# A change to a kernel

A Trainium2 kernel in Tile for eight cores. Each change is traced through the code before it is run; then its result is given, and at the end why.

## The inputs

From the reference program:

~~~python
D_MODEL = 1024
BATCH = 1
SEQ = 1024
DEPTH = 1
MEM_LEN = 256
EPS = 1e-6
NEG_INF = -1e30
CONV_DIM = D_MODEL
CONV_KERNEL = 31
SSD_INNER = 2 * D_MODEL
SSD_HEAD_DIM = 64
SSD_HEADS = SSD_INNER // SSD_HEAD_DIM
SSD_GROUPS = 4
SSD_STATE = 128
SSD_CONV = 4
SSD_CHUNK = 128
SSD_XBC = SSD_INNER + 2 * SSD_GROUPS * SSD_STATE
ATTN_HEADS = 16
ATTN_KV_HEADS = 4
ATTN_HEAD_DIM = 64
ATTN_DIM = ATTN_HEADS * ATTN_HEAD_DIM
ATTN_KV_DIM = ATTN_KV_HEADS * ATTN_HEAD_DIM
ATTN_WINDOW = 128
ATTN_BLOCK = 128
REL_BUCKETS = 32
REL_MAX_DIST = 128
XATTN_HEADS = 4
XATTN_HEAD_DIM = D_MODEL // XATTN_HEADS
N_BRANCH = 3
MLP_HIDDEN = 4 * D_MODEL
OFF_CONV = 0
OFF_Z = OFF_CONV + 2 * CONV_DIM
OFF_XBC = OFF_Z + SSD_INNER
OFF_DT = OFF_XBC + SSD_XBC
OFF_Q = OFF_DT + SSD_HEADS
OFF_K = OFF_Q + ATTN_DIM
OFF_V = OFF_K + ATTN_KV_DIM
OFF_GATE = OFF_V + ATTN_KV_DIM
IN_COLS = OFF_GATE + N_BRANCH * D_MODEL
kernel_name = "hybrid_conv_ssd_swa_gated_trunk"
~~~

The reference program's inputs, by name, type and shape, before any split over the cores:

~~~text
x: bfloat16 [1, 1024, 1024]
mem: bfloat16 [1, 256, 1024]
rel_table: bfloat16 [32, 16]
norm_mix: bfloat16 [1, 1024]
w_in: bfloat16 [1, 1024, 11808]
gate_bias: bfloat16 [1, 3, 1024]
conv_dw_w: bfloat16 [1, 31, 1024]
conv_dw_b: bfloat16 [1, 1024]
conv_ln_g: bfloat16 [1, 1024]
conv_ln_b: bfloat16 [1, 1024]
w_conv_out: bfloat16 [1, 1024, 1024]
ssd_conv_w: bfloat16 [1, 4, 3072]
ssd_conv_b: bfloat16 [1, 3072]
ssd_dt_bias: bfloat16 [1, 32]
ssd_A_log: bfloat16 [1, 32]
ssd_D: bfloat16 [1, 32]
ssd_norm_g: bfloat16 [1, 2048]
w_ssd_out: bfloat16 [1, 2048, 1024]
attn_q_norm: bfloat16 [1, 64]
attn_k_norm: bfloat16 [1, 64]
attn_sinks: bfloat16 [1, 16]
w_attn_out: bfloat16 [1, 1024, 1024]
w_mix_out: bfloat16 [1, 1024, 1024]
norm_xattn: bfloat16 [1, 1024]
norm_mem: bfloat16 [1, 1024]
w_xq: bfloat16 [1, 1024, 1024]
w_xkv: bfloat16 [1, 1024, 2048]
xattn_q_norm: bfloat16 [1, 256]
xattn_k_norm: bfloat16 [1, 256]
w_xo: bfloat16 [1, 1024, 1024]
norm_mlp: bfloat16 [1, 1024]
w_mlp_up: bfloat16 [1, 1024, 4096]
w_mlp_down: bfloat16 [1, 4096, 1024]
~~~

## The kernel

This version passes the check below. Parts that the changes do not touch are left out, as marked.

~~~python
import math
import numpy as np
import concourse.bass as bass
from concourse import mybir
from concourse.kernels.custom_comms.mesh import (
    tile_mesh_allgather_device,
    tile_mesh_alltoall_device,
)
F32 = mybir.dt.float32
F16 = mybir.dt.float16
BF16 = mybir.dt.bfloat16
ACT = mybir.ActivationFunctionType
ALU = mybir.AluOpType
AX = mybir.AxisListType
PSUM = bass.MemoryType.PSUM
GROUPS = [list(range(8))]
EPS = 1e-6
NEG = -1e30
O_Z = 2048
O_XBC = 4096
O_DT = O_XBC + 3072
O_Q = O_DT + 32
O_K = O_Q + 1024
O_V = O_K + 256
O_G = O_V + 256
# ... lines 26 to 51 left out
def kernel(tc, ins, outs):
    nc = tc.nc
    out = outs[0]
    PE, V, S, G, SP = nc.tensor, nc.vector, nc.scalar, nc.gpsimd, nc.sync
    def bcast3(ap2, n):
        return ap2.unsqueeze(2).to_broadcast([ap2.shape[0], ap2.shape[1], n])
    def bmid(ap2, n):
        return ap2.unsqueeze(1).to_broadcast([ap2.shape[0], n, ap2.shape[1]])
# ... lines 60 to 62 left out
    with es:
        es.enter_context(tc.manual_schedule(engines={mybir.EngineType.SP}))
        const = es.enter_context(tc.tile_pool(name="const", bufs=1))
        arena = es.enter_context(tc.tile_pool(name="arena", bufs=1))
        psum = es.enter_context(tc.tile_pool(name="psum", bufs=2, space=PSUM))
        dram = es.enter_context(tc.tile_pool(name="dram", bufs=1, space=bass.MemoryType.DRAM))
        def mm(shape=(128, 512), dt=F32, name="mm"):
            return psum.tile(list(shape), dt, tag="mm", bufs=2, name=name)
        def tr(shape, dt=F16, name="tr"):
            return psum.tile(list(shape), dt, tag="tr", bufs=3, name=name)
        def sm(shape, dt=F32, name="sm"):
            return psum.tile(list(shape), dt, tag="sm", bufs=3, name=name)
        class Reg:
            def __init__(self, start, size):
                self.cur, self.end, self.tags = start, start + size, {}
            def t(self, shape, dt, name, bufs=1):
                if name not in self.tags:
                    nb = int(np.prod(shape[1:])) * mybir.dt.size(dt)
                    nb = (nb + 31) // 32 * 32
                    self.tags[name] = self.cur
                    self.cur += nb * bufs
                    assert self.cur <= self.end, (name, self.cur, self.end)
                return arena.tile(list(shape), dt, name=name, tag=f"{name}_{self.tags[name]}", bufs=bufs,
                                  offset=self.tags[name])
            def sub(self, size):
                r = Reg(self.cur, size)
                self.cur += size
                assert self.cur <= self.end, (self.cur, self.end)
                return r
        KB = 1024
        KEEP0, KEEP_N = 0, 26 * KB + 416
        ATT0, ATT_N = KEEP0 + KEEP_N, 23 * KB
        CON0, CON_N = ATT0 + ATT_N, 12 * KB
        SSD0, SSD_N = CON0 + CON_N, 52 * KB
        PRJ0, PRJ_N = SSD0 + SSD_N, 38 * KB + 256
        U0 = PRJ0 + PRJ_N
        keep = Reg(KEEP0, KEEP_N)
        att = Reg(ATT0, ATT_N)
        early = Reg(CON0, CON_N)
        con = Reg(CON0, CON_N)
        ssd = Reg(SSD0, SSD_N)
        prj = Reg(PRJ0, PRJ_N)
        unit_off = [U0, U0 + 16 * KB, U0 + 32 * KB, PRJ0, PRJ0 + 16 * KB, SSD0, SSD0 + 16 * KB]
        SYNC, NOSYNC = mybir.DependencyClass.Sync, mybir.DependencyClass.NoSync
        def order(later, first, kind, why):
            tc.add_manual_dep(later.ins, first.ins.name,
                              mybir.DependencyInfo(kind, mybir.DependencyReason.DATA), reason=why)
        big = []
        def big_load(dst, src):
            d = SP.dma_start(out=dst, in_=src)
            if len(big) >= 2:
                order(d, big[-2], SYNC, "few loads in flight")
            big.append(d)
        def unit(slot, src, kb=8):
            w = arena.tile([128, kb, 8192 // kb], BF16, name=f"w{slot}", tag=f"w{slot}", offset=unit_off[slot])
            srck = src.rearrange("(k p) c -> p k c", p=128)
            for h in range(2):
                hk = slice(h * kb // 2, (h + 1) * kb // 2)
                big_load(w[:, hk, :], srck[:, hk, :])
            return w
        xown = keep.t([128, 1024], BF16, "xown")
        SP.dma_start(out=xown[:], in_=ins["x"][0])
        gmix = early.t([128, 1024], BF16, "gmix")
        S.dma_start(out=gmix[:], in_=ins["norm_mix"][0:1, :].partition_broadcast(128))
        pid = SP.partition_id()
        pid2 = nc.s_assert_within(SP.snap(pid >> 1), 0, 3)
        win = ins["w_in"][0].rearrange("(k p) c -> p k c", p=128)
        wqkd = prj.t([128, 8, 260], BF16, "wqkd")
        wch = prj.t([128, 8, 768], BF16, "wch")
        wz = prj.t([128, 8, 256], BF16, "wz")
        SP.dma_start(out=wqkd[:, :, 0:128], in_=win[:, :, bass.ds(pid * 128 + O_Q, 128)])
        SP.dma_start(out=wqkd[:, :, 128:192], in_=win[:, :, bass.ds(pid2 * 64 + O_K, 64)])
        SP.dma_start(out=wqkd[:, :, 192:256], in_=win[:, :, bass.ds(pid2 * 64 + O_V, 64)])
        SP.dma_start(out=wqkd[:, :, 256:260], in_=win[:, :, bass.ds(pid * 4 + O_DT, 4)])
        SP.dma_start(out=wch[:, :, 256:512], in_=win[:, :, bass.ds(pid * 256 + O_XBC, 256)])
        id32 = const.tile([128, 128], F32, name="id32")
        V.memset(id32[:], 1.0)
        G.affine_select(out=id32[:], in_=id32[:], pattern=[[-1, 128]], compare_op=ALU.is_equal,
                        fill=0.0, base=0, channel_multiplier=1)
        id16 = const.tile([128, 128], F16, name="id16")
        V.tensor_copy(id16[:], id32[:])
        idb = const.tile([128, 128], BF16, name="idb")
        V.tensor_copy(idb[:], id32[:])
        mhalf = const.tile([128, 32], F32, name="mhalf")
        V.memset(mhalf[:], -0.5)
        def rstd_of(dst, ss, n, eps=EPS):
            w = ss.shape[-1]
            V.tensor_scalar(dst, ss, 1.0 / n, eps, ALU.mult, ALU.add)
            G.tensor_tensor(out=dst, in0=dst, in1=mhalf[:, 0:w], op=ALU.pow)
        evac_i = [0]
        def evac(dst, src):
            evac_i[0] += 1
            if evac_i[0] % 2:
                return S.copy(dst, src)
            else:
                return V.tensor_copy(dst, src)
        ss_o = keep.t([128, 32], F32, "ss_o")
        rs_o = keep.t([128, 32], F32, "rs_o")
        uTs = [prj.t([128, 8, 512], F16, f"uT{j}") for j in range(2)]
        uTo = prj.t([128, 8, 128], F16, "uTo")
        def norm_T(src, g, ss, rs, dst, reg, ev=None, pp=None):
            junk = reg.t([128, 1024], F16, "njunk")
            S.activation(junk[:], src, ACT.Square, accum_out=ss)
            rstd_of(rs, ss, 1024)
            u = reg.t([128, 1024], F16, "nu")
            for j in range(2):
                js = slice(j * 512, (j + 1) * 512)
                V.scalar_tensor_tensor(u[:, js], src[:, js], rs, g[:, js], ALU.mult, ALU.mult)
                pt = (pp or tr)([128, 4, 128], F16, name="pt")
                for k in range(4):
                    PE.transpose(pt[:, k, :], u[:, (4 * j + k) * 128:(4 * j + k + 1) * 128], id16[:])
                last = (ev or evac)(dst[:, 4 * j:4 * j + 4, :], pt[:])
            return last
        uTo_done = norm_T(xown[:], gmix[:], ss_o[:, 0:1], rs_o[:, 0:1], uTo[:], early, ev=V.tensor_copy)
# ... lines 177 to 179 left out
        kvr = keep.t([128, 8, 512], F16, "kvr")
        ccs = es.enter_context(ExitStack())
        cc = ccs.enter_context(tc.collective(
            replica_groups=GROUPS, sems=6,
            shared_outs=[uTs[0][:], uTs[1][:], recvAt[:], recvAc[:], recvB[:], kvr[:]]))
        GATHER, SWAP = "R P F -> S P R F", "R P S F -> S P R F"
        def send(i, dst, src, **kw):
            return i, cc.remote_dma_broadcast_einops(dst, src, remote_sem=cc.sems[i], **kw), dst
        def receive(x):
            cc.wait_inc(cc.sems[x[0]], x[1], acquire=[x[2]])
        xu = [send(j, uTs[j][:], uTo[:, 4 * j:4 * j + 4, :].rearrange("p a b -> p (a b)"), repeat=GATHER)
              for j in range(2)]
        for x in xu:
            receive(x)
        def uT_blk(t, k):
            return uTs[k // 4][:, t, (k % 4) * 128:(k % 4 + 1) * 128]
        def uT_half(n, k):
            return uTs[k // 4][:, 4 * n:4 * n + 4, (k % 4) * 128:(k % 4 + 1) * 128]
        sv = const.tile([128, 3, 4], BF16, name="sv")
        S.dma_start(out=sv[:, 0, :], in_=ins["ssd_dt_bias"][0:1, :].partition_broadcast(128))
        S.dma_start(out=sv[:, 1, :], in_=ins["ssd_A_log"][0:1, :].partition_broadcast(128))
        S.dma_start(out=sv[:, 2, :], in_=ins["ssd_D"][0:1, :].partition_broadcast(128))
        relt = const.tile([33, 2], BF16, name="relt")
        V.memset(relt[:], 1.0)
        S.dma_start(out=relt[0:32, :], in_=ins["rel_table"][:, :])
        onehot = early.t([33, 384], BF16, "onehot")
        oh = nc.inline_tensor(_bucket_onehot().astype(ml_dtypes.bfloat16), name="bucket_onehot")
        S.dma_start(out=onehot[:], in_=oh[:, :])
        sink = const.tile([128, 2], BF16, name="sink")
        S.dma_start(out=sink[:], in_=ins["attn_sinks"][0:1, :].partition_broadcast(128))
        vrow = const.tile([128, 128], BF16, name="vrow")
# ... lines 211 to 214 left out
        S.dma_start(out=vrow[50:52, :], in_=ins["xattn_q_norm"][0].rearrange("(a c) -> a c", a=2))
        S.dma_start(out=vrow[52:54, :], in_=ins["xattn_k_norm"][0].rearrange("(a c) -> a c", a=2))
        S.dma_start(out=vrow[0:31, :], in_=ins["conv_dw_w"][0])
        S.dma_start(out=vrow[31:32, :], in_=ins["conv_dw_b"][0:1, :])
        scw = ins["ssd_conv_w"][0]
        for b in range(2):
            d = SP.dma_start(out=vrow[32 + 4 * b:36 + 4 * b, :], in_=scw[:, bass.ds(pid * 256 + b * 128, 128)])
            if b == 0:
                order(d, uTo_done, SYNC, "the gather of uT goes first")
        SP.dma_start(out=vrow[40:44, :], in_=scw[:, bass.ds(pid2 * 128 + 2048, 128)])
        SP.dma_start(out=vrow[44:48, :], in_=scw[:, bass.ds(pid2 * 128 + 2560, 128)])
        scb = ins["ssd_conv_b"]
        SP.dma_start(out=vrow[56:58, :], in_=scb[0, bass.ds(pid * 256, 256)].rearrange("(a c) -> a c", a=2))
        SP.dma_start(out=vrow[58:59, :], in_=scb[0:1, bass.ds(pid2 * 128 + 2048, 128)])
        SP.dma_start(out=vrow[59:60, :], in_=scb[0:1, bass.ds(pid2 * 128 + 2560, 128)])
        SP.dma_start(out=vrow[54:56, :],
                     in_=ins["ssd_norm_g"][0, bass.ds(pid * 256, 256)].rearrange("(a c) -> a c", a=2))
        SP.dma_start(out=wch[:, :, 512:640], in_=win[:, :, bass.ds(pid2 * 128 + (O_XBC + 2048), 128)])
        SP.dma_start(out=wch[:, :, 640:768], in_=win[:, :, bass.ds(pid2 * 128 + (O_XBC + 2560), 128)])
        SP.dma_start(out=wz[:], in_=win[:, :, bass.ds(pid * 256 + O_Z, 256)])
        SP.dma_start(out=wch[:, :, 0:128], in_=win[:, :, bass.ds(pid * 128, 128)])
        SP.dma_start(out=wch[:, :, 128:256], in_=win[:, :, bass.ds(pid * 128 + 1024, 128)])
        flag = const.tile([128, 2], F32, name="flag")
        fl = nc.inline_tensor(
            np.array([[1.0, 0.0]] * 4 + [[0.0, 1.0]] * 4, np.float32), name="kv_flag")
        SP.dma_start(out=flag[:], in_=fl[bass.ds(pid, 1), :].partition_broadcast(128))
        vrow2 = const.tile([40, 128], BF16, name="vrow2")
        SP.dma_start(out=vrow2[0:24, :], in_=ins["gate_bias"][0].rearrange("i (j c) -> (i j) c", c=128))
        SP.dma_start(out=vrow2[24:32, :], in_=ins["norm_xattn"][0].rearrange("(j c) -> j c", c=128))
        SP.dma_start(out=vrow2[32:40, :], in_=ins["norm_mlp"][0].rearrange("(j c) -> j c", c=128))
        tri32 = const.tile([128, 128], F32, name="tri32")
        V.memset(tri32[:], 1.0)
        G.affine_select(out=tri32[:], in_=tri32[:], pattern=[[1, 128]], compare_op=ALU.is_ge,
                        fill=0.0, base=0, channel_multiplier=-1)
        nmask = const.tile([128, 128], F32, name="nmask")
        V.tensor_scalar(nmask[:], tri32[:], 1.0, -NEG, ALU.subtract, ALU.mult)
        jm = const.tile([128, 128], BF16, name="jm")
        V.memset(jm[:], 1.0)
        G.affine_select(out=jm[:], in_=jm[:], pattern=[[1, 128]], compare_op=ALU.is_equal,
                        fill=0.0, base=-127, channel_multiplier=1)
        colz = const.tile([128, 1], F32, name="colz")
        V.memset(colz[:], 1.0)
        V.memset(colz[0:1, :], 0.0)
        lnq = const.tile([128, 1], F32, name="lnq")
        V.memset(lnq[:], math.log(0.25))
        onec = const.tile([128, 1], F32, name="onec")
        V.memset(onec[:], 1.0)
        sv32 = const.tile([128, 3, 4], F32, name="sv32")
        V.tensor_copy(sv32[:], sv[:])
        aexp = const.tile([128, 4], F32, name="aexp")
# ... lines 265 to 268 left out
        dtr = const.tile([128, 8, 4], F32, name="dtr")
        ssq = const.tile([128, 8, 3], F32, name="ssq")
        rsq = const.tile([128, 8, 3], F32, name="rsq")
        row_mm = []
        row_ps = {}
        def row_part(t, ks):
            if t not in row_ps:
                row_ps[t] = (mm, sm)[t % 2]((128, 260), name="prow")
            for k in ks:
                m_ = PE.matmul(row_ps[t][:], lhsT=uT_blk(t, k), rhs=wqkd[:, k, :], start=k == 0, stop=k == 7)
            row_mm.append(m_)
# ... lines 280 to 296 left out
        pv = const.tile([128, 64], F32, name="pv")
        V.tensor_copy(pv[:], pv_ps[:])
        ggk = const.tile([128, 1], F32, name="ggk")
        V.scalar_tensor_tensor(ggk[:], pv[:, 48:49], 0.125, pv[:, 49:50], ALU.mult, ALU.mult)
        id2 = const.tile([128, 128], BF16, name="id2")
        V.tensor_scalar(id2[:], idb[:], 2.0, None, ALU.mult)
        ones16 = const.tile([128, 1], BF16, name="ones16")
        V.memset(ones16[:], 1.0)
        xgg = const.tile([128, 2], F32, name="xgg")
# ... lines 306 to 311 left out
        rvd = dram.tile([2, 384], BF16, name="rvd")
        SP.dma_start(out=rvd[:], in_=rv[:])
        tb = att.t([128, 2, 256], BF16, "tb")
        rvd_ap = rvd[:]
        for h in range(2):
            han = bass.AP(rvd_ap.tensor, rvd_ap.offset + h * 384, [[1, 128], [1, 256]])
            with nc.allow_non_contiguous_dma(reason="hankel band"):
                SP.dma_start(out=tb[:, h, :], in_=han)
        wg = [unit(i, ins["w_in"][0][:, O_G + i * 1024:O_G + (i + 1) * 1024]) for i in range(2)]
        V.tensor_copy(tb[:, :, 0], sink[:])
        tb0 = att.t([128, 2, 256], BF16, "tb0")
        V.tensor_copy(tb0[:], tb[:])
        V.memset(tb0[:, :, 1:128], NEG)
        dtf = dtr[:].rearrange("p c h -> p (c h)")
        nab = const.tile([128, 32], F32, name="nab")
# ... lines 327 to 329 left out
        dtv = const.tile([128, 32], F32, name="dtv")
        V.scalar_tensor_tensor(dtv[:], dtf, 0.0, nab[:], ALU.max, ALU.add)
        da = const.tile([128, 32], F32, name="da")
# ... lines 333 to 336 left out
        one32 = const.tile([128, 128], F32, name="one32")
# ... lines 338 to 340 left out
        cs = const.tile([128, 2, 32], F32, name="cs")
        V.tensor_copy(cs[:], cs_ps[:])
        ncs = const.tile([128, 32], F32, name="ncs")
# ... lines 344 to 348 left out
        csd = dram.tile([32, 128], F32, name="csd")
        G.dma_start(out=csd[:], in_=csT[:])
        csb = arena.tile([128, 32, 128], F32, name="csb", tag="csb", offset=unit_off[2])
# ... lines 352 to 358 left out
        ecs = const.tile([128, 32], F32, name="ecs")
        S.activation(ecs[:], cs[:, 0, :], ACT.Exp, bias=lnq[:])
        cdec = const.tile([128, 32], F32, name="cdec")
        S.activation(cdec[:], cs[:, 1, :], ACT.Exp)
        dte = const.tile([128, 32], F32, name="dte")
        V.tensor_tensor(out=dte[:], in0=cs[:, 1, :], in1=cs[:, 0, :], op=ALU.subtract)
        S.activation(dte[:], dte[:], ACT.Exp)
        s1 = const.tile([128, 32], F32, name="s1")
        V.tensor_scalar(s1[:], dtv[:], 1.0 / 32, None, ALU.mult)
        s2 = const.tile([128, 32], F32, name="s2")
        V.tensor_tensor(out=s2[:], in0=s1[:], in1=dte[:], op=ALU.mult)
# ... lines 370 to 385 left out
            pk = tr([128, 128], F32, name="pk")
            PE.transpose(pk[:], kn[:], id32[:])
            V.tensor_scalar(kT[:, b * 128:(b + 1) * 128], pk[:], ggk[:], None, ALU.mult)
        def attn_block(b):
            lg = sm([128, 2, 256], F32, name="lg")
            tbx = tb0 if b == 0 else tb
            PE.matmul(lg[:].rearrange("p a b -> p (a b)"), lhsT=jm[:],
                      rhs=tbx[:].rearrange("p a b -> p (a b)"), start=True, stop=True)
            lo = 128 if b == 0 else 1
            for h in range(2):
                PE.matmul(lg[:, h, lo:256], lhsT=qT[:, h, b * 128:(b + 1) * 128],
                          rhs=kT[:, (b - 1) * 128 + lo:(b + 1) * 128],
                          start=False, stop=True, skip_group_check=True)
            nmx = att.t([128, 2], F32, "nmx", bufs=3)
            V.tensor_reduce(nmx[:], lg[:], AX.X, ALU.max, negate=True)
            pr = att.t([128, 2, 256], F16, "pr", bufs=2)
            sums = att.t([128, 2], F32, "sums", bufs=3)
            for h in range(2):
                S.activation(pr[:, h, :], lg[:, h, :], ACT.Exp, bias=nmx[:, h:h + 1],
                             accum_out=sums[:, h:h + 1])
            V.reciprocal(sums[:], sums[:])
            pt = tr([128, 4, 128], F16, name="ptp")
            for h in range(2):
                for kb in range(2):
                    PE.transpose(pt[:, h * 2 + kb, :], pr[:, h, kb * 128:(kb + 1) * 128], id16[:])
            pT = att.t([128, 4, 128], F16, "pT", bufs=2)
            evac(pT[:], pt[:])
            o = sm([128, 2, 64], F32, name="o")
            for h in range(2):
                if b > 0:
                    PE.matmul(o[:, h, :], lhsT=pT[:, h * 2, :], rhs=vz[:, b - 1, :], start=True, stop=False)
                PE.matmul(o[:, h, :], lhsT=pT[:, h * 2 + 1, :], rhs=vv[:, b, :], start=b == 0, stop=True)
            on = att.t([128, 128], F16, "on", bufs=2)
            V.tensor_tensor(out=on[:].rearrange("p (h d) -> p h d", h=2), in0=o[:],
                            in1=bcast3(sums[:], 64), op=ALU.mult)
            po = tr([128, 128], F16, name="po")
            PE.transpose(po[:], on[:], id16[:])
            evac(sendAt[:, b, :], po[:])
# ... lines 424 to 426 left out
        x_at = send(2, recvAt[:], sendAt[:], rearrange=SWAP)
        def proj_ch(m, n):
            ps = mm(name="pch")
            for k in range(8):
                PE.matmul(ps[:], lhsT=wch[:, k, m * 128:(m + 1) * 128], rhs=uT_half(n, k),
                          start=k == 0, stop=k == 7)
            return ps
# ... lines 434 to 445 left out
        def conv4(m, n):
            ps = mm(name="pc4")
            for k in range(4):
                PE.matmul(ps[:], lhsT=d4[:, m * 4 + k, :], rhs=xbp[:, m, n * 512 + k:n * 512 + k + 512],
                          start=k == 0, stop=False)
            PE.matmul(ps[:], lhsT=vrow[:], rhs=idb[:, 56 + m:57 + m].to_broadcast([128, 512]),
                      start=False, stop=True)
            th = ssd.t([128, 512], F32, "th", bufs=2)
            S.activation(th[:], ps[:], ACT.Tanh, scale=0.5)
            V.scalar_tensor_tensor(xbc[:, m, n * 512:(n + 1) * 512], th[:], 1.0, ps[:],
                                   ALU.add, ALU.mult)
        def proj_z(t):
            ps = mm((128, 256), name="pz")
            for k in range(8):
                PE.matmul(ps[:], lhsT=uT_blk(t, k), rhs=wz[:, k, :], start=k == 0, stop=k == 7)
            th = ssd.t([128, 256], F32, "thz", bufs=2)
            S.activation(th[:], ps[:], ACT.Tanh, scale=0.5)
            V.scalar_tensor_tensor(zs[:, t, :], th[:], 1.0, ps[:], ALU.add, ALU.mult)
        sendB = ssd.t([128, 8, 258], F16, "sendB")
        ssy = ssd.t([128, 8], F32, "ssy")
        half = const.tile([128, 8], F32, name="half")
        G.memset(half[:], 0.5)
        st = ssd.t([128, 256], F32, "st")
        state = [None]
        def h4(ap):
            return ap.rearrange("p (h d) -> p h d", h=4)
        def ssd_chunk(c):
            sl = slice(c * 128, (c + 1) * 128)
            c4 = slice(c * 4, c * 4 + 4)
            dc = ssd.t([128, 4, 128], F16, "dc", bufs=2)
            for h in range(4):
                S.activation(dc[:, h, :], csb[:, c * 4 + h, :], ACT.Exp, bias=ncs[:, c * 4 + h:c * 4 + h + 1])
            pt = tr([128, 3, 128], F16, name="ptx")
            for i in range(3):
                PE.transpose(pt[:, i, :], xbc[:, i, sl], id16[:])
            xb = ssd.t([128, 384], F16, "xb", bufs=2)
            S.copy(xb[:], pt[:].rearrange("p a b -> p (a b)"))
# ... lines 483 to 524 left out
                st16 = ssd.t([128, 256], F16, "st16", bufs=2)
                S.copy(st16[:], st[:])
                state[0] = st16
        for n in range(2):
            for m in range(4):
                ps = proj_ch(2 + m, n)
                evac(xbp[:, m, 3 + n * 512:3 + (n + 1) * 512], ps[:])
            for m in range(4):
                conv4(m, n)
            for c in range(4 * n, 4 * n + 4):
                proj_z(c)
                ssd_chunk(c)
        G.tensor_tensor(out=ssy[:], in0=ssy[:], in1=half[:], op=ALU.pow)
        G.tensor_copy(sendB[:, :, 256], ssy[:])
        G.tensor_tensor(out=sendB[:, :, 257], in0=ssy[:], in1=sendB[:, :, 256], op=ALU.subtract)
        x_b = send(3, recvB[:], sendB[:], rearrange=SWAP)
        hpad = con.t([128, 30 + 1024], F16, "hpad")
        V.memset(hpad[:, 0:30], 0.0)
        for n in range(2):
            ps_a = proj_ch(0, n)
            ps_g = proj_ch(1, n)
            th = ssd.t([128, 512], F32, "th", bufs=2)
            S.activation(th[:], ps_g[:], ACT.Tanh, scale=0.5)
            V.scalar_tensor_tensor(hpad[:, 30 + n * 512:30 + (n + 1) * 512], th[:], 1.0, ps_a[:],
                                   ALU.add, ALU.mult)
        mem = Reg(ATT0, 19 * KB)
        gmem = mem.t([128, 1024], BF16, "gmem")
        SP.dma_start(out=gmem[:], in_=ins["norm_mem"][0:1, :].partition_broadcast(128))
        wkv = mem.t([128, 8, 256], BF16, "wkv")
        SP.dma_start(out=wkv[:], in_=ins["w_xkv"][0].rearrange("(k p) c -> p k c", p=128))
        memT = mem.t([128, 8, 256], F16, "memT")
        for a in range(2):
            mr = mem.t([128, 1024], BF16, "memr", bufs=2)
            SP.dma_start(out=mr[:], in_=ins["mem"][0, a * 128:(a + 1) * 128, :])
            norm_T(mr[:], gmem[:], ss_o[:, 1 + a:2 + a], rs_o[:, 1 + a:2 + a],
                   memT[:, :, a * 128:(a + 1) * 128], mem, pp=mm)
        kvs = mem.t([128, 2, 256], F16, "kvs")
        for a in range(2):
            ps = mm((128, 256), name="pkv")
            for k in range(8):
                PE.matmul(ps[:], lhsT=memT[:, k, a * 128:(a + 1) * 128], rhs=wkv[:, k, :],
                          start=k == 0, stop=k == 7)
            junk = mem.t([128, 1024], F16, "njunk")
            S.activation(junk[:, 0:256], ps[:], ACT.Square, accum_out=ss_o[:, 3 + a:4 + a])
            rstd_of(rs_o[:, 3 + a:4 + a], ss_o[:, 3 + a:4 + a], 256)
            V.scalar_tensor_tensor(rs_o[:, 3 + a:4 + a], rs_o[:, 3 + a:4 + a], flag[:, 0:1], flag[:, 1:2],
                                   ALU.mult, ALU.add)
            V.tensor_scalar(kvs[:, a, :], ps[:], rs_o[:, 3 + a:4 + a], None, ALU.mult)
        x_kv = send(5, kvr[:], kvs[:].rearrange("p a c -> p (a c)"), repeat=GATHER)
        pg_ps = mm([128, 40], BF16, name="pg_ps")
        PE.transpose(pg_ps[:], vrow2[:], idb[0:40, 0:40])
        pg = const.tile([128, 40], F32, name="pg")
# ... lines 577 to 579 left out
        gT = keep.t([128, 24, 128], F16, "gT")
        def blocks_mm(rhs, w, h, base=None, name="pb2"):
            ps = mm((128, 4, 128), name=name)
            for jj in range(4):
                d0 = (4 * h + jj) * 128
                if base is not None:
                    PE.matmul(ps[:, jj, :], lhsT=base[:, d0:d0 + 128], rhs=id2[:], start=True, stop=False)
                n_ = len(rhs)
                for i, b in enumerate(rhs):
                    PE.matmul(ps[:, jj, :], lhsT=w[i // 8][:, i % 8, d0:d0 + 128], rhs=b,
                              start=i == 0 and base is None, stop=i == n_ - 1)
            return ps
        def gate(i):
            for h in range(2):
                ps = blocks_mm([uTo[:, k, :] for k in range(8)], [wg[i]], h, name="pg")
                for jj in range(4):
                    c = i * 8 + 4 * h + jj
                    S.activation(gT[:, c, :], ps[:, jj, :], ACT.Tanh, scale=0.5, bias=pg[:, c:c + 1])
# ... lines 598 to 616 left out
        x_ac = send(4, recvAc[:], sendAc[:], rearrange=SWAP)
        gate(2)
        late = Reg(PRJ0 + 32 * KB, 4 * KB)
# ... lines 620 to 622 left out
        SP.dma_start(out=lng[:], in_=ins["conv_ln_g"][0:1, :].partition_broadcast(128))
        SP.dma_start(out=lnb[:], in_=ins["conv_ln_b"][0:1, :].partition_broadcast(128))
        w_conv = unit(4, ins["w_conv_out"][0])
        w_ssd = [unit(1 - i, ins["w_ssd_out"][0][i * 1024:(i + 1) * 1024, :]) for i in range(2)]
        w_mix = unit(2, ins["w_mix_out"][0])
        for x in (x_at, x_b, x_ac, x_kv):
            receive(x)
        ccs.close()
        s2r = Reg(SSD0, SSD_N)
        s2r.cur += 32 * KB
        kxT = s2r.t([128, 8, 256], F16, "kxT")
        h1T = s2r.t([128, 8, 128], F32, "h1T")
        h2T = s2r.t([128, 8, 128], F32, "h2T")
        h2 = s2r.t([128, 1024], F32, "h2")
        w_xq = unit(5, ins["w_xq"][0])
        w_xo = unit(6, ins["w_xo"][0])
        a2 = Reg(ATT0, 23 * KB)
# ... lines 640 to 642 left out
        hid = a2.t([128, 32, 128], BF16, "hid")
# ... lines 644 to 647 left out
        def T8():
            return a2.t([128, 8, 128], F16, "T8", bufs=2)
        def tmp():
            return late2.t([128, 4, 128], F32, "tmp")
        def to_T4(src, dst, scale=None):
            pt = tr([128, 4, 128], F16, name="pt2")
            for i in range(4):
                PE.transpose(pt[:, i, :], src[:, i * 128:(i + 1) * 128], id16[:])
            if scale is not None:
                V.tensor_scalar(dst, pt[:], scale, None, ALU.mult)
            else:
                evac(dst, pt[:])
        def gated(dst, ps, i, h):
            V.scalar_tensor_tensor(dst, gT[:, i * 8 + 4 * h:i * 8 + 4 * h + 4, :], 1.0, ps[:], ALU.add, ALU.mult)
        with tc.high_priority():
            gss = const.tile([128, 4], F32, name="gss")
            rss = const.tile([128, 8], F32, name="rss")
# ... lines 665 to 667 left out
            grs = const.tile([128, 4], F32, name="grs")
# ... lines 669 to 679 left out
            mu = const.tile([128, 1], F32, name="mu")
            cth = c2.t([128, 1024], F32, "cth")
            S.activation(cth[:].rearrange("p (a b) -> p a b", a=8), hrow, ACT.Copy, accum_out=mu[:])
            nmu = const.tile([128, 1], F32, name="nmu")
# ... lines 684 to 720 left out
        m2 = Reg(ATT0 + 19 * KB, 4 * KB)
        def colsum(dst, sq, blocks):
            for i, b in enumerate(blocks):
                PE.matmul(dst, lhsT=sq[:, b, :], rhs=ones16[:], start=i == 0, stop=i == len(blocks) - 1)
        def pair_mm(rhs, w, p, ks=range(8), base=None, ps=None):
            more, whole = ps is not None, len(ks) == 8
            if not more:
                ps = (mm, sm)[p % 2]((128, 2, 128), name="pp")
            for jj in range(2):
                d0 = (2 * p + jj) * 128
                if base is not None:
                    PE.matmul(ps[:, jj, :], lhsT=base[:, d0:d0 + 128], rhs=id2[:], start=True, stop=False)
                for k in ks:
                    PE.matmul(ps[:, jj, :], lhsT=w[:, k, d0:d0 + 128], rhs=rhs[:, k, :],
                              start=k == ks[0] and base is None and not more and (whole or jj == 0),
                              stop=k == ks[-1], skip_group_check=not whole)
            return ps
        sq1 = c2.t([128, 8, 128], BF16, "sq1")
        hxT = T8()
        h1g = m2.t([128, 8, 128], F32, "h1g")
        for p in range(4):
            b = slice(2 * p, 2 * p + 2)
            ps = pair_mm(mT, w_mix, p, base=xown)
            V.tensor_tensor(out=hxT[:, b, :], in0=ps[:], in1=bcast3(pg[:, 24 + 2 * p:26 + 2 * p], 128), op=ALU.mult)
            S.activation(h1T[:, b, :], ps[:], ACT.Copy, scale=0.5)
            S.activation(sq1[:, b, :], ps[:], ACT.Square, scale=0.5)
            G.tensor_tensor(out=h1g[:, b, :], in0=h1T[:, b, :], in1=bcast3(pg[:, 32 + 2 * p:34 + 2 * p], 128),
                            op=ALU.mult)
        sqq = c2.t([128, 8, 128], BF16, "sqq")
        qxT = T8()
        pxT = c2.t([128, 8, 128], F16, "pxT")
        oxT = c2.t([128, 8, 128], F16, "oxT")
        qe = const.tile([128, 1], F32, name="qe")
        rq = const.tile([128, 4], F32, name="rq")
        nm = const.tile([128, 4], F32, name="nm")
        sx = const.tile([128, 4], F32, name="sx")
        ssp = tr([128, 8], F32, name="ssp")
        def xq_head(hh):
            b = slice(2 * hh, 2 * hh + 2)
            ps = pair_mm(hxT, w_xq, hh)
            V.tensor_copy(qxT[:, b, :], ps[:])
            S.activation(sqq[:, b, :], ps[:], ACT.Square)
        def head_scale(hh):
            h1_ = slice(hh, hh + 1)
            if hh == 0:
                colsum(ssp[:, 4:5], sq1, range(8))
                V.tensor_scalar(qe[:], ssp[:, 4:5], EPS / (256.0 * 1024.0), EPS * EPS / 256.0, ALU.mult, ALU.add)
            colsum(ssp[:, h1_], sqq, (2 * hh, 2 * hh + 1))
            V.tensor_scalar(rq[:, h1_], ssp[:, h1_], 1.0 / 256, qe[:], ALU.mult, ALU.add)
            G.tensor_tensor(out=rq[:, h1_], in0=rq[:, h1_], in1=mhalf[:, 0:1], op=ALU.pow)
        def softmax_head(hh):
            h1_ = slice(hh, hh + 1)
            lg = sm([128, 256], F32, name="lgx")
            for d in range(2):
                PE.matmul(lg[:], lhsT=qxT[:, hh * 2 + d, :], rhs=kxT[:, hh * 2 + d, :], start=d == 0, stop=d == 1)
            V.tensor_reduce(nm[:, h1_], lg[:], AX.X, ALU.max, negate=True)
            V.tensor_tensor(out=nm[:, h1_], in0=nm[:, h1_], in1=rq[:, h1_], op=ALU.mult)
            pxh = px[:, hh * 256:(hh + 1) * 256]
            S.activation(pxh, lg[:], ACT.Exp, bias=nm[:, h1_], scale=rq[:, h1_], accum_out=sx[:, h1_])
            V.reciprocal(sx[:, h1_], sx[:, h1_])
            V.tensor_scalar(pxh, pxh, sx[:, h1_], None, ALU.mult)
        def out_head(hh):
            b = slice(2 * hh, 2 * hh + 2)
            pt = tr([128, 2, 128], F16, name="ptx2")
            for i in range(2):
                PE.transpose(pt[:, i, :], px[:, hh * 256 + i * 128:hh * 256 + (i + 1) * 128], id16[:])
            S.copy(pxT[:, b, :], pt[:])
            po = tr([128, 2, 128], F32, name="pox")
            for d in range(2):
                for a in range(2):
                    PE.matmul(po[:, d, :], lhsT=kvr[:, 4 + hh, a * 256 + d * 128:a * 256 + (d + 1) * 128],
                              rhs=pxT[:, hh * 2 + a, :], start=a == 0, stop=a == 1)
            V.tensor_copy(oxT[:, b, :], po[:])
# ... lines 794 to 798 left out
            softmax_head(hh)
            if hh > 0:
                out_head(hh - 1)
        pxo = [pair_mm(oxT, w_xo, p, ks=range(6)) for p in range(4)]
        out_head(3)
        up_slots = [3, 4, 0, 1]
        w_up = [unit(up_slots[i], ins["w_mlp_up"][0][:, i * 1024:(i + 1) * 1024]) for i in range(4)]
        umT = T8()
        sq2 = c2.t([128, 8, 128], BF16, "sq1")
        for p in range(4):
            b = slice(2 * p, 2 * p + 2)
            ps = pair_mm(oxT, w_xo, p, ks=range(6, 8), ps=pxo[p])
            for jj in range(2):
                j = 2 * p + jj
                V.scalar_tensor_tensor(umT[:, j, :], ps[:, jj, :], pg[:, 32 + j:33 + j], h1g[:, j, :],
                                       ALU.mult, ALU.add)
        for p in range(4):
            b = slice(2 * p, 2 * p + 2)
            V.tensor_tensor(out=h2T[:, b, :], in0=pxo[p][:], in1=h1T[:, b, :], op=ALU.add)
            S.activation(sq2[:, b, :], h2T[:, b, :], ACT.Square)
        r2v = const.tile([128, 1], F32, name="r2v")
        for j in range(0, 32, 4):
            ps = mm((128, 4, 128), name="pup")
# ... lines 822 to 841 left out
        w_dn = []
        for n in range(2):
            for kh in range(2):
                w_dn.append(unit(dn_slots[2 * n + kh], dn[kh * 2048:(kh + 1) * 2048, n * 512:(n + 1) * 512], kb=16))
        orow = out[0].rearrange("(r p) d -> p r d", p=128)
        m3 = Reg(ATT0 + 19 * KB, 4 * KB)
        og_at = unit_off[4]
        for c0, cn in ((0, 512), (512, 256), (768, 256)):
            csl = slice(c0, c0 + cn)
            n, w0 = c0 // 512, c0 % 512
            pd = mm((128, cn), name="pdn")
            for k in range(32):
                PE.matmul(pd[:], lhsT=hid[:, k, :], rhs=w_dn[2 * n + k // 16][:, k % 16, w0:w0 + cn],
                          start=k == 0, stop=k == 31)
            ob = m3.t([128, cn], BF16, f"ob{c0}")
            V.scalar_tensor_tensor(ob[:], pd[:], r2v[:], h2[:, csl], ALU.mult, ALU.add)
            og = arena.tile([128, 8, cn], BF16, name=f"og{c0}", tag=f"og{c0}", offset=og_at)
            og_at += 16 * cn
            tile_mesh_allgather_device(tc, og[:], ob[:], "R P F -> S P R F", replica_groups=GROUPS)
            SP.dma_start(out=orow[:, :, csl], in_=og[:])
~~~

## The check

Each version is built for the chip and then run in the instruction-level simulator with its race detector on. The run must end, and the outputs must be finite and agree with the reference within bounds. A version can fail by a data race, a semaphore race, a deadlock, NaN or inf, wrong values, a read of memory that it has not written, or a refusal by the build. The simulator fills memory that was never written with NaN and refuses most reads of bytes that still belong to an earlier tile. Tile gives a tile its slot at its first write; tiles of one tag take their slots in the order in which the code first writes them, while other ready work may be reordered; a deadlock over slots is found when the kernel is built.

## Change 1, to the kernel above

~~~diff
--- before.py
+++ after.py
@@ -90,11 +90,11 @@
                 assert self.cur <= self.end, (self.cur, self.end)
                 return r
         KB = 1024
-        KEEP0, KEEP_N = 0, 26 * KB + 416
+        KEEP0, KEEP_N = 0, 27 * KB + 416
         ATT0, ATT_N = KEEP0 + KEEP_N, 23 * KB
         CON0, CON_N = ATT0 + ATT_N, 12 * KB
         SSD0, SSD_N = CON0 + CON_N, 52 * KB
-        PRJ0, PRJ_N = SSD0 + SSD_N, 38 * KB + 256
+        PRJ0, PRJ_N = SSD0 + SSD_N, 38 * KB + 128
         U0 = PRJ0 + PRJ_N
         keep = Reg(KEEP0, KEEP_N)
         att = Reg(ATT0, ATT_N)
@@ -124,6 +124,13 @@
         SP.dma_start(out=xown[:], in_=ins["x"][0])
         gmix = early.t([128, 1024], BF16, "gmix")
         S.dma_start(out=gmix[:], in_=ins["norm_mix"][0:1, :].partition_broadcast(128))
+        mem = Reg(U0, 32 * KB)
+        memr = []
+        for a in range(2):
+            memr.append(mem.t([128, 1024], BF16, f"memr{a}"))
+            SP.dma_start(out=memr[a][:], in_=ins["mem"][0, a * 128:(a + 1) * 128, :])
+        gmem = mem.t([128, 1024], BF16, "gmem")
+        SP.dma_start(out=gmem[:], in_=ins["norm_mem"][0:1, :].partition_broadcast(128))
         pid = SP.partition_id()
         pid2 = nc.s_assert_within(SP.snap(pid >> 1), 0, 3)
         win = ins["w_in"][0].rearrange("(k p) c -> p k c", p=128)
@@ -134,7 +141,6 @@
         SP.dma_start(out=wqkd[:, :, 128:192], in_=win[:, :, bass.ds(pid2 * 64 + O_K, 64)])
         SP.dma_start(out=wqkd[:, :, 192:256], in_=win[:, :, bass.ds(pid2 * 64 + O_V, 64)])
         SP.dma_start(out=wqkd[:, :, 256:260], in_=win[:, :, bass.ds(pid * 4 + O_DT, 4)])
-        SP.dma_start(out=wch[:, :, 256:512], in_=win[:, :, bass.ds(pid * 256 + O_XBC, 256)])
         id32 = const.tile([128, 128], F32, name="id32")
         V.memset(id32[:], 1.0)
         G.affine_select(out=id32[:], in_=id32[:], pattern=[[-1, 128]], compare_op=ALU.is_equal,
@@ -191,6 +197,10 @@
               for j in range(2)]
         for x in xu:
             receive(x)
+        memT = mem.t([128, 8, 256], F16, "memT")
+        for a in range(2):
+            norm_T(memr[a][:], gmem[:], ss_o[:, 1 + a:2 + a], rs_o[:, 1 + a:2 + a],
+                   memT[:, :, a * 128:(a + 1) * 128], mem)
         def uT_blk(t, k):
             return uTs[k // 4][:, t, (k % 4) * 128:(k % 4 + 1) * 128]
         def uT_half(n, k):
@@ -217,10 +227,10 @@
         S.dma_start(out=vrow[0:31, :], in_=ins["conv_dw_w"][0])
         S.dma_start(out=vrow[31:32, :], in_=ins["conv_dw_b"][0:1, :])
         scw = ins["ssd_conv_w"][0]
+        d = SP.dma_start(out=wch[:, :, 256:512], in_=win[:, :, bass.ds(pid * 256 + O_XBC, 256)])
+        order(d, uTo_done, SYNC, "the gather of uT goes first")
         for b in range(2):
-            d = SP.dma_start(out=vrow[32 + 4 * b:36 + 4 * b, :], in_=scw[:, bass.ds(pid * 256 + b * 128, 128)])
-            if b == 0:
-                order(d, uTo_done, SYNC, "the gather of uT goes first")
+            SP.dma_start(out=vrow[32 + 4 * b:36 + 4 * b, :], in_=scw[:, bass.ds(pid * 256 + b * 128, 128)])
         SP.dma_start(out=vrow[40:44, :], in_=scw[:, bass.ds(pid2 * 128 + 2048, 128)])
         SP.dma_start(out=vrow[44:48, :], in_=scw[:, bass.ds(pid2 * 128 + 2560, 128)])
         scb = ins["ssd_conv_b"]
@@ -234,6 +244,8 @@
         SP.dma_start(out=wz[:], in_=win[:, :, bass.ds(pid * 256 + O_Z, 256)])
         SP.dma_start(out=wch[:, :, 0:128], in_=win[:, :, bass.ds(pid * 128, 128)])
         SP.dma_start(out=wch[:, :, 128:256], in_=win[:, :, bass.ds(pid * 128 + 1024, 128)])
+        wkv = mem.t([128, 8, 256], BF16, "wkv")
+        SP.dma_start(out=wkv[:], in_=ins["w_xkv"][0].rearrange("(k p) c -> p k c", p=128))
         flag = const.tile([128, 2], F32, name="flag")
         fl = nc.inline_tensor(
             np.array([[1.0, 0.0]] * 4 + [[0.0, 1.0]] * 4, np.float32), name="kv_flag")
@@ -317,7 +329,6 @@
             han = bass.AP(rvd_ap.tensor, rvd_ap.offset + h * 384, [[1, 128], [1, 256]])
             with nc.allow_non_contiguous_dma(reason="hankel band"):
                 SP.dma_start(out=tb[:, h, :], in_=han)
-        wg = [unit(i, ins["w_in"][0][:, O_G + i * 1024:O_G + (i + 1) * 1024]) for i in range(2)]
         V.tensor_copy(tb[:, :, 0], sink[:])
         tb0 = att.t([128, 2, 256], BF16, "tb0")
         V.tensor_copy(tb0[:], tb[:])
@@ -386,6 +397,7 @@
             pk = tr([128, 128], F32, name="pk")
             PE.transpose(pk[:], kn[:], id32[:])
             V.tensor_scalar(kT[:, b * 128:(b + 1) * 128], pk[:], ggk[:], None, ALU.mult)
+        last_exp = [None]
         def attn_block(b):
             lg = sm([128, 2, 256], F32, name="lg")
             tbx = tb0 if b == 0 else tb
@@ -401,8 +413,8 @@
             pr = att.t([128, 2, 256], F16, "pr", bufs=2)
             sums = att.t([128, 2], F32, "sums", bufs=3)
             for h in range(2):
-                S.activation(pr[:, h, :], lg[:, h, :], ACT.Exp, bias=nmx[:, h:h + 1],
-                             accum_out=sums[:, h:h + 1])
+                last_exp[0] = S.activation(pr[:, h, :], lg[:, h, :], ACT.Exp, bias=nmx[:, h:h + 1],
+                                           accum_out=sums[:, h:h + 1])
             V.reciprocal(sums[:], sums[:])
             pt = tr([128, 4, 128], F16, name="ptp")
             for h in range(2):
@@ -461,6 +473,20 @@
             th = ssd.t([128, 256], F32, "thz", bufs=2)
             S.activation(th[:], ps[:], ACT.Tanh, scale=0.5)
             V.scalar_tensor_tensor(zs[:, t, :], th[:], 1.0, ps[:], ALU.add, ALU.mult)
+        def memory_kv():
+            for a in range(2):
+                ps = mm((128, 256), name="pkv")
+                for k in range(8):
+                    PE.matmul(ps[:], lhsT=memT[:, k, a * 128:(a + 1) * 128], rhs=wkv[:, k, :],
+                              start=k == 0, stop=k == 7)
+                junk = mem.t([128, 1024], F16, "njunk")
+                S.activation(junk[:, 0:256], ps[:], ACT.Square, accum_out=ss_o[:, 3 + a:4 + a])
+                rstd_of(rs_o[:, 3 + a:4 + a], ss_o[:, 3 + a:4 + a], 256)
+                V.scalar_tensor_tensor(rs_o[:, 3 + a:4 + a], rs_o[:, 3 + a:4 + a], flag[:, 0:1], flag[:, 1:2],
+                                       ALU.mult, ALU.add)
+                V.tensor_scalar(kvs[:, a, :], ps[:], rs_o[:, 3 + a:4 + a], None, ALU.mult)
+            xs.append(send(5, kvr[:], kvs[:].rearrange("p a c -> p (a c)"), repeat=GATHER))
+        xs = []
         sendB = ssd.t([128, 8, 258], F16, "sendB")
         ssy = ssd.t([128, 8], F32, "ssy")
         half = const.tile([128, 8], F32, name="half")
@@ -474,7 +500,9 @@
             c4 = slice(c * 4, c * 4 + 4)
             dc = ssd.t([128, 4, 128], F16, "dc", bufs=2)
             for h in range(4):
-                S.activation(dc[:, h, :], csb[:, c * 4 + h, :], ACT.Exp, bias=ncs[:, c * 4 + h:c * 4 + h + 1])
+                d = S.activation(dc[:, h, :], csb[:, c * 4 + h, :], ACT.Exp, bias=ncs[:, c * 4 + h:c * 4 + h + 1])
+                if c == 0 and h == 0:
+                    order(d, last_exp[0], NOSYNC, "csb comes late")
             pt = tr([128, 3, 128], F16, name="ptx")
             for i in range(3):
                 PE.transpose(pt[:, i, :], xbc[:, i, sl], id16[:])
@@ -525,10 +553,14 @@
                 st16 = ssd.t([128, 256], F16, "st16", bufs=2)
                 S.copy(st16[:], st[:])
                 state[0] = st16
+        kvs = keep.t([128, 2, 256], F16, "kvs")
         for n in range(2):
             for m in range(4):
                 ps = proj_ch(2 + m, n)
                 evac(xbp[:, m, 3 + n * 512:3 + (n + 1) * 512], ps[:])
+            if n == 0:
+                memory_kv()
+                wg = [unit(i, ins["w_in"][0][:, O_G + i * 1024:O_G + (i + 1) * 1024]) for i in range(2)]
             for m in range(4):
                 conv4(m, n)
             for c in range(4 * n, 4 * n + 4):
@@ -547,30 +579,6 @@
             S.activation(th[:], ps_g[:], ACT.Tanh, scale=0.5)
             V.scalar_tensor_tensor(hpad[:, 30 + n * 512:30 + (n + 1) * 512], th[:], 1.0, ps_a[:],
                                    ALU.add, ALU.mult)
-        mem = Reg(ATT0, 19 * KB)
-        gmem = mem.t([128, 1024], BF16, "gmem")
-        SP.dma_start(out=gmem[:], in_=ins["norm_mem"][0:1, :].partition_broadcast(128))
-        wkv = mem.t([128, 8, 256], BF16, "wkv")
-        SP.dma_start(out=wkv[:], in_=ins["w_xkv"][0].rearrange("(k p) c -> p k c", p=128))
-        memT = mem.t([128, 8, 256], F16, "memT")
-        for a in range(2):
-            mr = mem.t([128, 1024], BF16, "memr", bufs=2)
-            SP.dma_start(out=mr[:], in_=ins["mem"][0, a * 128:(a + 1) * 128, :])
-            norm_T(mr[:], gmem[:], ss_o[:, 1 + a:2 + a], rs_o[:, 1 + a:2 + a],
-                   memT[:, :, a * 128:(a + 1) * 128], mem, pp=mm)
-        kvs = mem.t([128, 2, 256], F16, "kvs")
-        for a in range(2):
-            ps = mm((128, 256), name="pkv")
-            for k in range(8):
-                PE.matmul(ps[:], lhsT=memT[:, k, a * 128:(a + 1) * 128], rhs=wkv[:, k, :],
-                          start=k == 0, stop=k == 7)
-            junk = mem.t([128, 1024], F16, "njunk")
-            S.activation(junk[:, 0:256], ps[:], ACT.Square, accum_out=ss_o[:, 3 + a:4 + a])
-            rstd_of(rs_o[:, 3 + a:4 + a], ss_o[:, 3 + a:4 + a], 256)
-            V.scalar_tensor_tensor(rs_o[:, 3 + a:4 + a], rs_o[:, 3 + a:4 + a], flag[:, 0:1], flag[:, 1:2],
-                                   ALU.mult, ALU.add)
-            V.tensor_scalar(kvs[:, a, :], ps[:], rs_o[:, 3 + a:4 + a], None, ALU.mult)
-        x_kv = send(5, kvr[:], kvs[:].rearrange("p a c -> p (a c)"), repeat=GATHER)
         pg_ps = mm([128, 40], BF16, name="pg_ps")
         PE.transpose(pg_ps[:], vrow2[:], idb[0:40, 0:40])
         pg = const.tile([128, 40], F32, name="pg")
@@ -625,13 +633,12 @@
         w_conv = unit(4, ins["w_conv_out"][0])
         w_ssd = [unit(1 - i, ins["w_ssd_out"][0][i * 1024:(i + 1) * 1024, :]) for i in range(2)]
         w_mix = unit(2, ins["w_mix_out"][0])
-        for x in (x_at, x_b, x_ac, x_kv):
+        for x in (x_at, x_b, x_ac, xs[0]):
             receive(x)
         ccs.close()
         s2r = Reg(SSD0, SSD_N)
         s2r.cur += 32 * KB
         kxT = s2r.t([128, 8, 256], F16, "kxT")
-        h1T = s2r.t([128, 8, 128], F32, "h1T")
         h2T = s2r.t([128, 8, 128], F32, "h2T")
         h2 = s2r.t([128, 1024], F32, "h2")
         w_xq = unit(5, ins["w_xq"][0])
@@ -722,7 +729,7 @@
         def colsum(dst, sq, blocks):
             for i, b in enumerate(blocks):
                 PE.matmul(dst, lhsT=sq[:, b, :], rhs=ones16[:], start=i == 0, stop=i == len(blocks) - 1)
-        def pair_mm(rhs, w, p, ks=range(8), base=None, ps=None):
+        def pair_mm(rhs, w, p, ks=range(8), base=None, ps=None, hl=None):
             more, whole = ps is not None, len(ks) == 8
             if not more:
                 ps = (mm, sm)[p % 2]((128, 2, 128), name="pp")
@@ -730,22 +737,27 @@
                 d0 = (2 * p + jj) * 128
                 if base is not None:
                     PE.matmul(ps[:, jj, :], lhsT=base[:, d0:d0 + 128], rhs=id2[:], start=True, stop=False)
+                if hl is not None:
+                    for i in range(2):
+                        PE.matmul(ps[:, jj, :], lhsT=id16x[:], rhs=hl[:, i, 2 * p + jj, :],
+                                  start=i == 0 and jj == 0, stop=False, skip_group_check=True)
                 for k in ks:
                     PE.matmul(ps[:, jj, :], lhsT=w[:, k, d0:d0 + 128], rhs=rhs[:, k, :],
-                              start=k == ks[0] and base is None and not more and (whole or jj == 0),
+                              start=k == ks[0] and base is None and hl is None and not more and (whole or jj == 0),
                               stop=k == ks[-1], skip_group_check=not whole)
             return ps
         sq1 = c2.t([128, 8, 128], BF16, "sq1")
         hxT = T8()
-        h1g = m2.t([128, 8, 128], F32, "h1g")
+        h1s = m2.t([128, 2, 8, 128], F16, "h1s")
+        id16x = const.tile([128, 128], F16, name="id16x")
+        V.tensor_scalar(id16x[:], id16[:], 16.0, None, ALU.mult)
         for p in range(4):
             b = slice(2 * p, 2 * p + 2)
             ps = pair_mm(mT, w_mix, p, base=xown)
             V.tensor_tensor(out=hxT[:, b, :], in0=ps[:], in1=bcast3(pg[:, 24 + 2 * p:26 + 2 * p], 128), op=ALU.mult)
-            S.activation(h1T[:, b, :], ps[:], ACT.Copy, scale=0.5)
+            S.activation(h1s[:, 0, b, :], ps[:], ACT.Copy, scale=1.0 / 32)
             S.activation(sq1[:, b, :], ps[:], ACT.Square, scale=0.5)
-            G.tensor_tensor(out=h1g[:, b, :], in0=h1T[:, b, :], in1=bcast3(pg[:, 32 + 2 * p:34 + 2 * p], 128),
-                            op=ALU.mult)
+            V.scalar_tensor_tensor(h1s[:, 1, b, :], ps[:], 1.0 / 32, h1s[:, 0, b, :], ALU.mult, ALU.subtract)
         sqq = c2.t([128, 8, 128], BF16, "sqq")
         qxT = T8()
         pxT = c2.t([128, 8, 128], F16, "pxT")
@@ -799,7 +811,7 @@
             softmax_head(hh)
             if hh > 0:
                 out_head(hh - 1)
-        pxo = [pair_mm(oxT, w_xo, p, ks=range(6)) for p in range(4)]
+        pxo = [pair_mm(oxT, w_xo, p, ks=range(6), hl=h1s) for p in range(4)]
         out_head(3)
         up_slots = [3, 4, 0, 1]
         w_up = [unit(up_slots[i], ins["w_mlp_up"][0][:, i * 1024:(i + 1) * 1024]) for i in range(4)]
@@ -808,14 +820,17 @@
         for p in range(4):
             b = slice(2 * p, 2 * p + 2)
             ps = pair_mm(oxT, w_xo, p, ks=range(6, 8), ps=pxo[p])
-            for jj in range(2):
-                j = 2 * p + jj
-                V.scalar_tensor_tensor(umT[:, j, :], ps[:, jj, :], pg[:, 32 + j:33 + j], h1g[:, j, :],
-                                       ALU.mult, ALU.add)
+            if p % 2:
+                for jj in range(2):
+                    j = 2 * p + jj
+                    S.activation(umT[:, j, :], ps[:, jj, :], ACT.Copy, scale=pg[:, 32 + j:33 + j])
+            else:
+                V.tensor_tensor(out=umT[:, b, :], in0=ps[:], in1=bcast3(pg[:, 32 + 2 * p:34 + 2 * p], 128),
+                                op=ALU.mult)
         for p in range(4):
             b = slice(2 * p, 2 * p + 2)
-            V.tensor_tensor(out=h2T[:, b, :], in0=pxo[p][:], in1=h1T[:, b, :], op=ALU.add)
-            S.activation(sq2[:, b, :], h2T[:, b, :], ACT.Square)
+            S.activation(sq2[:, b, :], pxo[p][:], ACT.Square)
+            V.tensor_copy(h2T[:, b, :], pxo[p][:])
         r2v = const.tile([128, 1], F32, name="r2v")
         for j in range(0, 32, 4):
             ps = mm((128, 4, 128), name="pup")
@@ -845,17 +860,21 @@
                 w_dn.append(unit(dn_slots[2 * n + kh], dn[kh * 2048:(kh + 1) * 2048, n * 512:(n + 1) * 512], kb=16))
         orow = out[0].rearrange("(r p) d -> p r d", p=128)
         m3 = Reg(ATT0 + 19 * KB, 4 * KB)
-        og_at = unit_off[4]
-        for c0, cn in ((0, 512), (512, 256), (768, 256)):
-            csl = slice(c0, c0 + cn)
-            n, w0 = c0 // 512, c0 % 512
-            pd = mm((128, cn), name="pdn")
-            for k in range(32):
-                PE.matmul(pd[:], lhsT=hid[:, k, :], rhs=w_dn[2 * n + k // 16][:, k % 16, w0:w0 + cn],
-                          start=k == 0, stop=k == 31)
-            ob = m3.t([128, cn], BF16, f"ob{c0}")
-            V.scalar_tensor_tensor(ob[:], pd[:], r2v[:], h2[:, csl], ALU.mult, ALU.add)
-            og = arena.tile([128, 8, cn], BF16, name=f"og{c0}", tag=f"og{c0}", offset=og_at)
+        cols = ((0, 512), (512, 256), (768, 256))
+        ogs, og_at = [], unit_off[4]
+        for c0, cn in cols:
+            ogs.append(arena.tile([128, 8, cn], BF16, name=f"og{c0}", tag=f"og{c0}", offset=og_at))
             og_at += 16 * cn
-            tile_mesh_allgather_device(tc, og[:], ob[:], "R P F -> S P R F", replica_groups=GROUPS)
-            SP.dma_start(out=orow[:, :, csl], in_=og[:])
+        with tc.collective(replica_groups=GROUPS, shared_outs=[og[:] for og in ogs], sems=3) as cc:
+            for x, (c0, cn) in enumerate(cols):
+                csl = slice(c0, c0 + cn)
+                n, w0 = c0 // 512, c0 % 512
+                pd = mm((128, cn), name="pdn")
+                for k in range(32):
+                    PE.matmul(pd[:], lhsT=hid[:, k, :], rhs=w_dn[2 * n + k // 16][:, k % 16, w0:w0 + cn],
+                              start=k == 0, stop=k == 31)
+                ob = m3.t([128, cn], BF16, f"ob{c0}")
+                V.scalar_tensor_tensor(ob[:], pd[:], r2v[:], h2[:, csl], ALU.mult, ALU.add)
+                inc = cc.remote_dma_broadcast_einops(ogs[x][:], ob[:], remote_sem=cc.sems[x], repeat=GATHER)
+                cc.wait_inc(cc.sems[x], inc, acquire=[ogs[x][:]])
+                SP.dma_start(out=orow[:, :, csl], in_=ogs[x][:])
~~~

### Trace

1. Hunks in diff order.
 - `KEEP_N` gains 1024 bytes and `PRJ_N` loses 128, so `U0` moves by 896.
 - `mem` becomes `Reg(U0, 32 * KB)`. `memr0`, `memr1` and `gmem` are loaded first on SP.
 - The `wch[:, :, 256:512]` load moves behind the gather of uT and takes over the manual order on `uTo_done`.
 - The memory's `norm_T` moves behind `receive(xu)` and uses tag `tr`. The `wkv` load moves up.
 - `wg` moves into the chunk loop, after `memory_kv()`.
 - `last_exp` orders the first `dc` exponential.
 - `kvs` moves to `keep`; send 5 goes out earlier, through `xs[0]`.
 - `h1T` and `h1g` give way to `h1s` (fp16 high and low), `id16x`, and `hl` in `pair_mm`.
 - `umT`, `sq2` and `h2T` are read directly from `pxo`.
 - The tail's three all-gathers become one collective with `sems=3`.

2. Regions. `kvs` is 2·256·2 = 1024 bytes, exactly the growth of `keep`. The printed `prj` tiles are wqkd 4160, wch 12288, wz 4096, uTs 16384 and uTo 2048, in all 38976. The new `PRJ_N` is 39040, so they fit with 64 to spare.

3. Does the whole SBUF still fit? The arena now ends at 27K+416 + 23K + 12K + 52K + 38K+128 + 48K = 205344 bytes. The Trainium skill's SBUF page puts usable space at about 208 KiB, leaving about 7,500 for `const`.
 The printed constants, each rounded to 32 bytes:
 - id32 to mhalf 1152; sv, relt, sink 96; vrow, flag, vrow2 544; tri32, nmask, jm 1280;
 - colz, lnq, onec, sv32, aexp 192; dtr, ssq, rsq 320; pv, ggk, id2, ones16, xgg 608;
 - nab, dtv, da 384; one32 512; cs, ncs 384; ecs, cdec, dte, s1, s2 640; half, pg 192;
 - gss, rss, grs, mu, nmu 160; qe, rq, nm, sx, r2v 160.

 The sum is 6624, and `id16x` makes it 6880. That leaves about 600 bytes for constants in left-out lines. The printed lines do not overflow, but the margin is thin and stays open as a risk.

4. `mem` layout from `U0`: memr0 0–2K, memr1 2–4K, gmem 4–6K, memT 6–10K, njunk 10–12K, nu 12–14K, wkv 14–18K. It overlaps unit slots 0 and 1 and stays below slot 2 at 32K, where `csb` lives. Is `wg` able to overwrite memory data still in use? `unit(0)` and `unit(1)` are written after `memory_kv()` in the code, and their first writes wait for the release of these tiles. Last readers are the `pkv` matmuls and the `njunk` activation, all traced earlier.

5. Can SP, kept in code order, stall for ever at `wg`? It waits for `memory_kv`, which needs `wkv`, `flag`, `memr` and `gmem`, all issued earlier on SP. It also needs `mm` banks behind `proj_ch(2..5, 0)`, whose `wch` columns 256:768 were issued earlier too. Nothing in that chain needs a DMA behind `wg`. The first reader of `wg` is `gate`, later. The printed lines contain no wait cycle.

6. The moved `wch` load: `order(d, uTo_done, SYNC, ...)` now sits on it, and the `vrow` loads follow on in-order SP. `proj_ch(2, 0)` reads those columns far later, through Tile's dependency on `wch`.

7. `order(d, last_exp[0], NOSYNC, ...)`: is `last_exp[0]` still None? The calls of `attn_block` are in left-out lines 424–426, before `send(2, ...)` consumes `sendAt`; `ssd_chunk(0)` runs later. Both instructions are on ScalarE, and no attention block reads `dc`, so the edge points backwards in code order.

8. Memory norms: `tr` has three slots. Each `pt` is filled by four transposes and drained by `evac`. `ss_o[:, 1:3]` and `rs_o[:, 1:3]` are the former columns. In `memory_kv`, `kvs` is bound before the call and `xs` too; `pkv` takes `mm` with 256 fp32, half a bank. Send 5 uses its own semaphore, `cc.sems[5]`, and the destination `kvr` has been in `shared_outs` since the collective opened. `receive(xs[0])` still precedes `ccs.close()`.

9. `h1s` numbers: high = fp16(ps/32), low = ps/32 − high, and `id16x` is 16·I, so 16·(high+low) = ps/2. That equals the old `h1T`. A low part in fp16's subnormal range has a step near 6e-8, about 1e-6 after the factor 16. Size is 2·8·128·2 = 4096 bytes, the full `m2` region that `h1g` held. The low part's instruction has one PSUM input, `ps`, and one SBUF input, which the PSUM page allows.

10. Bits in `pair_mm(..., ks=range(6), hl=h1s)` for p=0:
 - jj=0, i=0 has `start=True` and clears the bank's bits;
 - jj=0, i=1 adds, then k=0..5 add, since `hl is None` is false;
 - jj=1, i=0 has `start=False` on clear bits and overwrites; i=1 and k=0..5 add.

 The second call has `hl=None` and `more` true, so k=6 and 7 add for both jj. The PSUM page states this rule for one bank × quadrant with disjoint columns. p=3 behaves alike. `lhsT=id16x` leaves partition = feature and column = token, matching `w[:, k, d0:d0+128]`.

11. Slots: the early `hl` matmuls could start before `oxT` exists. `pxo` holds two `mm` and two `sm` banks, as before. First writes follow code order per tag, so they come after the last `lgx`; `out_head(3)` needs only `tr`, where `ssp` holds one of three. No wait closes on itself.

12. Consumers: `umT` = (h1 + attention)·pg, equal to the old sum. The odd p uses `ACT.Copy` with a [128,1] pointer scale, which the ScalarE table page allows generally. Even p repeats the `hxT` form. `h2T` is copied from the full sum, so no added term is lost. `sq2` shares the `sq1` slot, whose reader `colsum` is earlier. No printed line still names `h1T` or `h1g`.

13. Tail: the three `og` tiles take 8K + 4K + 4K = 16K from `unit_off[4]`, the whole of slot 4. They are now claimed when the collective opens, before the down matmuls. Slot 4 last held `w_up[1]` in the printed lines, and its readers precede. `dn_slots` is in left-out lines; if it named slot 4, claiming `og` early would collide with `w_dn`. Slots 2, 5, 6 and 3 are free no later than 4, but the value is not printed.

14. Tail semaphores: x = 0, 1, 2 each use their own `cc.sems[x]`, with one broadcast and one `wait_inc` each. Every core sends x before waiting for x, so round 0 completes everywhere without round 1. The SP store reads `ogs[x]` after `acquire`. `ob0`, `ob512` and `ob768` are separate, 2048 bytes in `m3`. They overlap `h1s`, whose last reader is the `pxo` matmuls.

15. No fault follows from the printed lines. The riskiest new access is the peers' write into `ogs` over slot 4, closed by `shared_outs=[og[:] for og in ogs]` as far as the slot's old tile is `w_up[1]`. The remaining exposure is the constant margin of about 600 bytes (H) and `dn_slots` (D). A pass is forecast.

Verdict before the run: it passes the check (chance of passing: 77 in 100).

### Result

The version passed the check.

## Why change 1 passed

A near version deadlocked:

~~~text
concourse.bass_interp.DeadlockException: Deadlock detected!
Tile pc4_914 (needed by I-915, InstMatmult from kernel.py::462) is waiting for a slot of tag 'mm' of pool 'psum' (bufs=2); all of that tag's slots are held by pkv_883, pkv_898.
Tile njunk_892 (needed by I-893, InstActivation from kernel.py::484) is waiting for a slot of tag 'njunk_166432' of pool 'arena' (bufs=1); live tiles on the bytes of that tag's free slots: w0_441.
Tile dc_1081 (needed by I-1082, InstActivation from kernel.py::504) is waiting for a slot of tag 'dc_100864' of pool 'arena' (bufs=2); all of that tag's slots are held by dc_1018, dc_962.
[cut]
~~~

From that version to this one:

~~~diff
--- before.py
+++ after.py
@@ -330,5 +330,4 @@
             with nc.allow_non_contiguous_dma(reason="hankel band"):
                 SP.dma_start(out=tb[:, h, :], in_=han)
-        wg = [unit(i, ins["w_in"][0][:, O_G + i * 1024:O_G + (i + 1) * 1024]) for i in range(2)]
         V.tensor_copy(tb[:, :, 0], sink[:])
         tb0 = att.t([128, 2, 256], BF16, "tb0")
@@ -562,4 +561,5 @@
             if n == 0:
                 memory_kv()
+                wg = [unit(i, ins["w_in"][0][:, O_G + i * 1024:O_G + (i + 1) * 1024]) for i in range(2)]
             for m in range(4):
                 conv4(m, n)
~~~

The change could most easily have broken where the memory's buffers moved onto the bytes of weight slots 0 and 1. `mem = Reg(U0, 32 * KB)` and `unit_off = [U0, U0 + 16 * KB, ...` start at the same byte, and `njunk` at offset 10 KB lies inside slot 0.

`memory_kv()` takes a fresh `njunk` tile for its `ACT.Square`. Tile gives that tile its bytes only at its first write. In the near version `wg = [unit(i, ...` stands before the attention code, so the slot 0 tile does not wait for the `njunk` of `memory_kv()`. It takes its bytes once the `pkv` matmuls have released `memT` and `wkv`, while no `njunk` is live. The message shows the result: `njunk_892` waits for a slot and the live tile on its bytes is `w0_441`. That tile is released only after its reader, `gate`, which comes later in the code and whose own `mm` tiles come after `pc4_914`. The `pkv` tiles then keep both `mm` slots, and `pc4_914` in `conv4` waits for one.

Here `wg` is built right after `memory_kv()`, so every `mem` tile is written before `w0` in the code, and the build without a deadlock shows that the slots were taken in that order. The weight load then waits for `njunk`, `memT` and `wkv` to be released, which needs nothing from `wg`. The rule, from the stated slot behaviour and the message: a tile cannot be placed over a live tile whose last reader itself has to wait for the waiting code, as `gate` does here through the order of the `mm` tiles.

The trace in hindsight. The forecast was right. Steps 4 and 5 decided it: the overlap of `mem` with slots 0 and 1, and no need of `wg` behind `memory_kv()`. Step 4's "Last readers are the `pkv` matmuls and the `njunk` activation" is false: within that memory work the last reader of `memT` and `wkv` is the second `pkv` group, but `njunk` is only written, by the activation, and never read. Step 1's "loaded first on SP" is loose, since the load of `xown` stands before them. Step 11's "so they come after the last `lgx`" holds only for the two `sm` tiles of `pxo`; the two `mm` tiles follow only earlier `mm` tiles. The recounts stand: 38976 against 39040 bytes, an arena of 205344, printed constants of 6880, about 600 left over. Steps 3, 7 and 13 rested on left-out lines. The pass settles the space margin, and for the checker the claim of slot 4 by `ogs`; it does not settle that claim for the chip.

To carry over. When scratch tiles are moved onto the bytes of a weight slot, check that the last scratch tile is first written before the weight load in the code, or that the weight's last reader comes before it.
